# A change to a kernel

A Trainium2 kernel in Tile for eight cores. Each change is traced through the code before it is run; then its result is given, and at the end why.

## The inputs

From the reference program:

~~~python
D_MODEL = 1024
BATCH = 1
SEQ = 1024
DEPTH = 1
D_MIX = D_MODEL
ATTN_HEADS = 8
ATTN_KV_HEADS = 2
ATTN_HEAD_DIM = 64
ATTN_GROUP = ATTN_HEADS // ATTN_KV_HEADS
WINDOW = 128
BLOCK = 128
N_BUCKETS = 32
MAX_DISTANCE = 128
GDN_HEADS = 4
GDN_HEAD_DIM = 128
CONV_K = 5
CHUNK = 64
N_DIR = 2
D_FF = 4 * D_MODEL
EPS = 1e-6
ATTN_Q = ATTN_HEADS * ATTN_HEAD_DIM
ATTN_KV = ATTN_KV_HEADS * ATTN_HEAD_DIM
GDN_W = GDN_HEADS * GDN_HEAD_DIM
D_IN = ATTN_Q + 2 * ATTN_KV + 4 * GDN_W + 2 * N_DIR * GDN_HEADS
SPLIT_POINTS = (ATTN_Q,
                ATTN_Q + ATTN_KV,
                ATTN_Q + 2 * ATTN_KV,
                ATTN_Q + 2 * ATTN_KV + 3 * GDN_W,
                ATTN_Q + 2 * ATTN_KV + 4 * GDN_W,
                ATTN_Q + 2 * ATTN_KV + 4 * GDN_W + N_DIR * GDN_HEADS)
kernel_name = "hymba_swa_gdn_relu2_encoder"
_drawn_inputs = setup_float32
def setup_float32(seed: int = 0) -> dict:
    key = jax.random.key(0)
    ks = jax.random.split(key, 16)
    nrm = lambda k, shape, scale: jax.random.normal(k, shape, dtype=jnp.float32) * scale
    gain = lambda k, shape: 1.0 + 0.02 * jax.random.normal(k, shape, dtype=jnp.float32)
    dt = jnp.exp(jax.random.uniform(ks[7], (DEPTH, N_DIR, GDN_HEADS), minval=math.log(1e-3), maxval=math.log(1e-1)))
    return {
        "x": nrm(ks[0], (BATCH, SEQ, D_MODEL), 1.0),
        "norm_mix_w": gain(ks[1], (DEPTH, D_MODEL)),
        "w_in": nrm(ks[2], (DEPTH, D_MODEL, D_IN), D_MODEL ** -0.5),
        "rel_bias": nrm(ks[3], (N_BUCKETS, ATTN_HEADS), 0.5),
        "attn_sink": nrm(ks[4], (DEPTH, ATTN_HEADS), 1.0),
        "conv_w": nrm(ks[5], (DEPTH, CONV_K, 3 * GDN_W), CONV_K ** -0.5),
        "gdn_a_log": jnp.log(jax.random.uniform(ks[6], (DEPTH, N_DIR, GDN_HEADS), minval=1.0, maxval=16.0)),
        "gdn_dt_bias": dt + jnp.log(-jnp.expm1(-dt)),
        "gdn_norm_w": gain(ks[8], (DEPTH, GDN_HEAD_DIM)),
        "w_out": nrm(ks[9], (DEPTH, D_MIX, D_MODEL), D_MIX ** -0.5),
        "norm_ffn_w": gain(ks[10], (DEPTH, D_MODEL)),
        "w_ffn_in": nrm(ks[11], (DEPTH, D_MODEL, D_FF), D_MODEL ** -0.5),
        "w_ffn_out": nrm(ks[12], (DEPTH, D_FF, D_MODEL), D_FF ** -0.5),
        "norm_final_w": gain(ks[13], (D_MODEL,)),
    }
def setup_float32(seed=0):
    import zlib
    import numpy as np
    out = dict(_drawn_inputs(seed))
    spreads = {}
    factors = {'norm_mix_w': 3.943,
     'attn_sink': 64.0,
     'gdn_norm_w': 6.504,
     'norm_ffn_w': 11.493,
     'norm_final_w': 20.031,
     'rel_bias': 3.047}
    for name, (base, spread) in spreads.items():
        noise = np.random.default_rng([zlib.crc32(name.encode()), seed]).standard_normal(out[name].shape)
        drawn = base * np.exp(spread * noise) if base else spread * noise
        out[name] = __import__('jax').numpy.asarray(drawn.astype(out[name].dtype))
    for name, factor in factors.items():
        out[name] = (out[name] * factor).astype(out[name].dtype)
    return out
def setup_inputs():
    return {k: jnp.asarray(v).astype(jnp.bfloat16) for k, v in setup_float32(0).items()}
~~~

## The kernel

This version passes the check below. Parts that the changes do not touch are left out, as marked.

~~~python
import contextlib
import math
import ml_dtypes
import numpy as np
import concourse.bass as bass
from concourse import mybir
from concourse.libnrt import PhysicalAddress, get_dma_mask_from_physical, logical_to_physical_core_id
BF = mybir.dt.bfloat16
F32 = mybir.dt.float32
ALU = mybir.AluOpType
AF = mybir.ActivationFunctionType
AX = mybir.AxisListType
NEG = -1.0e30
EPS = 1e-6
def input_shard_spec():
    return {}
def _buckets(rel):
    nb, max_exact = 16, 8
    base = np.where(rel > 0, nb, 0)
    n = np.abs(rel)
    lr = np.log(np.maximum(n, 1).astype(np.float32) / np.float32(max_exact)) / np.float32(math.log(128 / max_exact))
    large = np.minimum(max_exact + (lr.astype(np.float32) * np.float32(nb - max_exact)).astype(np.int32), nb - 1)
    return base + np.where(n < max_exact, n, large)
# ... lines 24 to 58 left out
def _route(arm, rank):
    phys = logical_to_physical_core_id(arm.logical - arm.logical % 8 + rank, arm.node_id_4) % 128
    pa = PhysicalAddress.from_phys(phys)
    return dict(pid=pa.pnc, routing_id=pa.rid, dma_engine_mask=get_dma_mask_from_physical(int(arm) % 128, phys))
def _engines(arm, src_rank, dst_rank):
    ph = [logical_to_physical_core_id(arm.logical - arm.logical % 8 + r, arm.node_id_4) % 128 for r in (src_rank, dst_rank)]
    return bin(get_dma_mask_from_physical(ph[0], ph[1])).count("1")
def kernel(tc, ins, outs):
    nc = tc.nc
    sp, act, dve, pe, pool = nc.sync, nc.scalar, nc.vector, nc.tensor, nc.gpsimd
    ca_np, cb1_np, cb2_np, oh_np, pm_np = _tables()
    ca_d = nc.inline_tensor(ca_np, name="tab_ca")
# ... lines 71 to 74 left out
    hdram = nc.dram_tensor("hankel_rows", [8, 512], BF)
    POOL = [mybir.EngineType.Pool]
# ... lines 77 to 83 left out
    d_a = act.partition_id() % 2
    h_g = pool.partition_id() // 2
    x_in = ins["x"][0]
    w_in = ins["w_in"][0].rearrange("(k p) n -> p k n", p=128)
# ... lines 88 to 91 left out
    with tc.sbuf_pool(name="sb", bufs=1) as sb, tc.psum_pool(name="ps", bufs=1) as psp:
        def ps(tag="c"):
            return psp.tile([128, 512], F32, name="ps_" + tag, tag=tag, bufs=2)
        def psf():
            return ps("f")
        def t(shape, dt=BF, name=None, tag=None, bufs=1):
            return sb.tile(shape, dt, name=name, tag=tag or name, bufs=bufs)
        def t2(shape, dt=BF, name=None):
            return t(shape, dt, name, "s2", S2)
        def t8(shape, name):
            return t(shape, BF, name, "s8", S8)
        def r4(ap, a=4):
            return ap.rearrange("p (a b) -> p a b", a=a)
        def ch(ap, i):
            return ap[:, i * 128:(i + 1) * 128]
        def fl(ap):
            return ap.rearrange("p a b -> p (a b)")
        def bc(ap, n=128):
            return ap.unsqueeze(2).to_broadcast([128, ap.shape[1], n])
# ... lines 111 to 118 left out
        dve.memset(xT[:, :, 0:128], 0.0)
        pj = t([128, 3, 516], name="pj", tag="s4", bufs=4)
        dve.memset(pj[:, :, 0:2], 0.0)
        W = {(hf, li): t([128, 4, 128], name=f"W{hf}_{li}") for hf in range(2) for li in range(5)}
        for hf in range(2):
            for li in range(5):
                pool.memset(W[hf, li][:], 0.0)
        W[0, 5] = t([128, 4, 64], name="W0_5")
        W[1, 5] = t([128, 4, 64], name="W1_5")
# ... lines 128 to 132 left out
        def load_x(b):
            dst = xh[:, b, :] if b < 4 else x4[:]
            sp.dma_start(out=dst, in_=x_in[bass.ds((b + d_sp * (7 - 2 * b)) * 128, 128), :])
        wq = t8([128, 3, 8, 128], "wqkv")
        def load_wq(j):
            sp.dma_start(out=wq[:, j], in_=w_in[:, :, bass.ds(768 + j * 512 + h_sp * 128, 128)])
# ... lines 139 to 141 left out
        P_, I_, PERM, JP = ca[:, 0:128], ca[:, 128:256], ca[:, 256:261], ca[:, 264:392]
# ... lines 143 to 163 left out
        J_ = cb2[:, 1152:1280]
        MK2 = [cb1[:, 1024:1152], cb2[:, 1024:1152]]
        MB = [[cbx[:, 128 + i * 128:256 + i * 128] for i in range(7)] for cbx in (cb1, cb2)]
# ... lines 167 to 183 left out
        qkv_o = t([128, 3, 512], name="qkv_o")
        k_r = t([128, 512], name="k_r")
        vq_r = t([128, 2, 512], name="vq_r")
        gs_o = t([128, 8], F32, name="gs_o")
# ... lines 188 to 190 left out
        es = contextlib.ExitStack()
        cc = es.enter_context(tc.collective(replica_groups=[list(range(8))], shared_outs=[k_r[:], vq_r[:], gs_r[:], recv[:]], sems=4))
        sem_g, sem_k, sem_v, sem_a = cc.sems
        def pair_send(dst, srcs, sem):
            for arm in tc.SwitchCoreId(POOL):
                route = _route(arm, (arm.logical % 8) ^ 1)
                cc.remote_dma(dst, srcs, remote_sem=sem, **route)
                cc.wait_inc(sem, _engines(arm, (arm.logical % 8) ^ 1, arm.logical % 8), acquire=[dst], expected_ns=2500)
        vcol = t([128, 32], F32, name="vcol")
        NMW, NFW, GNW, CW = vcol[:, 0:8], vcol[:, 8:16], vcol[:, 16:17], vcol[:, 17:32]
# ... lines 201 to 207 left out
        def x_stats(b):
            xb = xh[:, b, :] if b < 4 else x4[:]
            jk = t2([128, 1024], name="junk")
            act.activation(jk[:, 0:576], xb[:, 0:576], AF.Square, scale=1.0 / 32, accum_out=ssx[:, b:b + 1])
            dve.scalar_tensor_tensor(out=jk[:, 576:1024], in0=xb[:, 576:1024], scalar=1.0 / 1024, in1=xb[:, 576:1024],
                                     op0=ALU.mult, op1=ALU.mult, accum_out=ssx[:, 5 + b:6 + b])
        def x_rstd(lo, hi):
            dve.tensor_tensor(out=rsx[:, lo:hi], in0=ssx[:, lo:hi], in1=ssx[:, 5 + lo:5 + hi], op=ALU.add)
            act.activation(rsx[:, lo:hi], rsx[:, lo:hi], AF.Ln, bias=epsb[:, 0:1])
            act.activation(rsb[:, lo:hi], rsx[:, lo:hi], AF.Exp, scale=-0.5)
        def x_rows(lo, hi):
            pr = psf()
            n = (hi - lo) * 128
            for b in range(lo, hi):
                pe.matmul(ch(pr, b - lo), rsb[:, b:b + 1].to_broadcast([128, 128]), P_, start=True, stop=True)
            pe.matmul(pr[:, n:n + hi - lo], P_, rsb[:, lo:hi], start=True, stop=True)
            act.copy(rrow[:, 128 + lo * 128:128 + hi * 128], pr[:, 0:n])
            dve.tensor_copy(rct[:, 1 + lo:1 + hi], pr[:, n:n + hi - lo])
        def x_step(b):
            xb = xh[:, b, :] if b < 4 else x4[:]
            pts = []
            for q in range(2):
                pt = ps("ab"[q])
                pts.append(pt)
                for i in range(4):
                    k = q * 4 + i
                    pe.matmul(pt[:, i * 128:(i + 1) * 128], xb[:, k * 128:(k + 1) * 128], P_, start=True, stop=True)
            act.copy(xT[:, 0:4, 128 + b * 128:256 + b * 128], r4(pts[0][:]))
            dve.tensor_copy(xT[:, 4:8, 128 + b * 128:256 + b * 128], r4(pts[1][:]))
        def warm(n, pw=None):
            for _ in range(n):
                pe.matmul((pw or pwm)[:], ones_b[:], ones_b[:].unsqueeze(1).to_broadcast([128, 4, 128]), start=True, stop=True)
        def after(b_, a_):
            tc.add_manual_dep(b_.ins, a_.ins.name, mybir.DependencyInfo(mybir.DependencyClass.NoSync, mybir.DependencyReason.DATA), reason="activation table order")
        def proj(j, c0, c1, pp):
            for k in range(8):
                pe.matmul(pp, wq[:, j, k, :], xT[:, k, 128 + c0:128 + c1], start=(k == 0), stop=(k == 7))
        cdiag = t([128, 3, 5, 128], name="cdiag", tag="s4", bufs=4)
        def make_cdiag(j, eng):
            eng.tensor_tensor(out=cdiag[:, j], in0=I_.unsqueeze(1).to_broadcast([128, 5, 128]),
                              in1=CW[:, j * 5:j * 5 + 5].unsqueeze(2).to_broadcast([128, 5, 128]), op=ALU.mult)
        def conv_mm(j, pp):
            for i, tap in enumerate((0, 1, 2, 3, 4)):
                pe.matmul(pp[:], cdiag[:, j, tap, :], pj[:, j, tap:tap + 512], start=(i == 0), stop=(i == 4))
        def conv_silu(j, pp, split=False):
            th = t([128, 512], F32, name="th", bufs=2)
            for c_ in ((slice(0, 256), slice(256, 512)) if split else (slice(0, 512),)):
                act.activation(th[:, c_], pp[:, c_], AF.Tanh, scale=0.5)
                dve.scalar_tensor_tensor(out=qkv_o[:, j, c_], in0=th[:, c_], scalar=1.0, in1=pp[:, c_], op0=ALU.add, op1=ALU.mult)
        def conv(j, pp):
            conv_mm(j, pp)
            conv_silu(j, pp)
        ngg = [t([128, 4], F32, name=f"ngg{i}") for i in range(2)]
        beta = [t([128, 4], F32, name=f"beta{i}") for i in range(2)]
        UB = [cb1[:, 0:128], cb2[:, 0:128]]
        gc = [t([128, 8], F32, name=f"gc{i}") for i in range(2)]
# ... lines 264 to 266 left out
        def split_g(f):
            dve.tensor_scalar(out=gh[f][:], in0=ngg[f][:], scalar1=-1.0, scalar2=None, op0=ALU.mult)
            dve.scalar_tensor_tensor(out=gl[f][:], in0=ngg[f][:], scalar=-1.0, in1=gh[f][:], op0=ALU.mult, op1=ALU.subtract)
# ... lines 270 to 272 left out
        skb = [t([128, 4], F32, name=f"skb{i}") for i in range(2)]
        rkb = [t([128, 4], F32, name=f"rkb{i}") for i in range(2)]
        rq = [t([128, 4], F32, name=f"rq{i}") for i in range(2)]
        ssk = [t([128, 8], F32, name=f"ssk{i}") for i in range(2)]
        E1 = t([128, 2, 4, 128], F32, name="E1", tag="s4", bufs=4)
        E2 = t([128, 2, 4, 128], F32, name="E2", tag="s4", bufs=4)
        kbvb = t([128, 2, 4, 256], name="kbvb", tag="s4", bufs=4)
        nwu = t([128, 2, 4, 256], name="nwu", tag="s4", bufs=4)
        kd = t2([128, 2, 4, 128], name="kd")
        qkT = t2([128, 2, 4, 128], name="qkT")
        Fm = t2([128, 2, 4, 128], name="Fm")
        RQ = t2([128, 2, 4, 128], name="RQ")
        qe = t2([128, 2, 4, 128], name="qe")
        An = [t([128, 4, 128], name=f"An{i}") for i in range(2)]
        X = [t([128, 4, 128], name=f"X{i}") for i in range(2)]
        XT = [t([128, 4, 128], name=f"XT{i}") for i in range(2)]
        kT = [qkv_o[:, 1], k_r[:]]
        vT = [qkv_o[:, 2], vq_r[:, 0]]
        qT = [qkv_o[:, 0], vq_r[:, 1]]
        ebs = [None, None]
        def gate_mm(f):
            pg = psf()
            for lhs, o in ((UB[f], pg[:, 0:4]), (ones_b[:], pg[:, 4:8])):
                pe.matmul(o, lhs, gh[f][:], start=True, stop=False)
                pe.matmul(o, lhs, gl[f][:], start=False, stop=True)
            return pg
        def gate_fin(f, pg):
            dve.tensor_scalar(out=gcn[f][:], in0=pg[:, 0:4], scalar1=-1.0, scalar2=None, op0=ALU.mult)
            dve.tensor_copy(gc[f][:], pg[:, 0:8])
            dve.tensor_tensor(out=ekd[f][:], in0=gc[f][:, 4:8], in1=gc[f][:, 0:4], op=ALU.subtract)
            act.activation(egc[f][:], gc[f][:], AF.Exp)
        def make_G(f):
            pG = ps()
            for i in range(4):
                g_mm(f, i, ch(pG, i), True)
            return pG
        def g_mm(f, i, o, last):
            pe.matmul(o, gh[f][:, i:i + 1].to_broadcast([128, 128]), UB[f], start=True, stop=False)
            pe.matmul(o, gl[f][:, i:i + 1].to_broadcast([128, 128]), UB[f], start=False, stop=last)
        def make_E1(f, pG):
            d1 = t([128, 512], F32, name="dd", tag="th", bufs=2)
            for i in range(4):
                if i % 2 == 0 or f == 1:
                    act.activation(ch(d1, i), ch(pG, i), AF.Relu, bias=gcn[f][:, i:i + 1])
                else:
                    dve.tensor_scalar(out=ch(d1, i), in0=ch(pG, i), scalar1=gcn[f][:, i:i + 1], scalar2=0.0, op0=ALU.add, op1=ALU.max)
            act.activation(fl(E1[:, f, 0:2]), d1[:, 0:256], AF.Exp, scale=-1.0)
            act.activation(fl(E1[:, f, 2:4]), d1[:, 256:512], AF.Exp, scale=-1.0)
            eb = t([128, 512], name="eb", bufs=2)
            act.activation(eb[:], pG[:], AF.Exp)
            ebs[f] = eb
        def make_E2(f):
            act.activation(ekd[f][:], ekd[f][:], AF.Exp)
            pG2 = ps()
            for i in range(4):
                g_mm(f, i, ch(pG2, i), False)
                pe.matmul(ch(pG2, i), I_, MK2[f], start=False, stop=True)
            for i in range(4):
                act.activation(E2[:, f, i, :], ch(pG2, i), AF.Exp, bias=gcn[f][:, i:i + 1])
        def pre_A1(f, sq):
            pss = ps()
            for i in range(4):
                pe.matmul(pss[:, i:i + 1], ch(sq, i), ones_b[:, 0:1], start=True, stop=True)
            pk = ps()
            for i in range(4):
                pe.matmul(ch(pk, i), ch(kT[f], i), ch(kT[f], i), start=True, stop=True)
            dve.tensor_scalar(out=ssk[f][:, 0:4], in0=pss[:, 0:4], scalar1=4 * EPS, scalar2=None, op0=ALU.add)
            dve.reciprocal(nbr[f][:], ssk[f][:, 0:4])
            dve.scalar_tensor_tensor(out=nbr[f][:], in0=nbr[f][:], scalar=-1.0, in1=beta[f][:], op0=ALU.mult, op1=ALU.mult)
            for i in range(4):
                dve.scalar_tensor_tensor(out=An[f][:, i, :], in0=ch(pk, i), scalar=nbr[f][:, i:i + 1], in1=E1[:, f, i, :], op0=ALU.mult, op1=ALU.mult)
        def pre_A2(f):
            m1 = t([128, 4, 128], name="m1", bufs=1)
            dve.tensor_tensor(out=m1[:], in0=An[f][:], in1=MB[f][0].unsqueeze(1).to_broadcast([128, 4, 128]), op=ALU.mult)
            px = ps()
            for i in range(4):
                pe.matmul(ch(px, i), I_, I_, start=True, stop=False)
                pe.matmul(ch(px, i), m1[:, i, :], I_, start=False, stop=True)
            dve.tensor_tensor(out=X[f][:], in0=m1[:], in1=I_.unsqueeze(1).to_broadcast([128, 4, 128]), op=ALU.add)
            act.copy(fl(XT[f][:]), px[:])
            dve.tensor_tensor(out=skb[f][:], in0=nbr[f][:], in1=egc[f][:, 0:4], op=ALU.mult)
        def half(ap, b, o):
            return ap.rearrange("p (q two b) -> p q two b", two=2, b=b)[:, :, o, :]
        LV = (2, 4, 8, 16, 32, 64)
        def level_w(f, li):
            b = LV[li]
            od = 1 - f
            pw = ps("ab"[f])
            for i in range(4):
                o = pw[:, i * 64:(i + 1) * 64].rearrange("p (q b) -> p q b", b=b)
                pe.matmul(o, An[f][:, i, :], half(XT[f][:, i, :], b, od), start=True, stop=True)
            Wt = W[f, li]
            if b < 64:
                dst = half(fl(Wt[:]), b, od)
            else:
                dst = fl(Wt[:]).rearrange("p (q b) -> p q b", b=b)
            mk = half(MB[f][li + 1], b, od)
            nq = 64 // b
            dve.tensor_tensor(out=dst.rearrange("p (a q) b -> p a q b", a=4), in0=pw[:, 0:256].rearrange("p (a q b) -> p a q b", a=4, b=b),
                              in1=mk.unsqueeze(1).to_broadcast([128, 4, nq, b]), op=ALU.mult)
        def level_x(f, li):
            b = LV[li]
            od = 1 - f
            Wt = W[f, li]
            pz = ps("ab"[f])
            for i in range(4):
                o = pz[:, i * 64:(i + 1) * 64].rearrange("p (q b) -> p q b", b=b)
                w_odd = half(Wt[:, i, :], b, od) if b < 64 else Wt[:, i, :].rearrange("p (q b) -> p q b", b=b)
                pe.matmul(o, X[f][:, i, :], w_odd, start=True, stop=True)
            xo = half(fl(XT[f][:]), b, od)
            dve.tensor_tensor(out=xo, in0=pz[:, 0:256].rearrange("p (q b) -> p q b", b=b), in1=xo, op=ALU.add)
            if b < 64:
                for i in range(4):
                    o = pz[:, 256 + i * 64:256 + (i + 1) * 64].rearrange("p (q b) -> p q b", b=b)
                    pe.matmul(o, I_, half(X[f][:, i, :], b, f), start=True, stop=False)
                    pe.matmul(o, Wt[:, i, :], half(X[f][:, i, :], b, f), start=False, stop=True)
                act.copy(half(fl(X[f][:]), b, f), pz[:, 256:512].rearrange("p (q b) -> p q b", b=b))
        def k_side(f):
            pk = ps()
            for i in range(4):
                pe.matmul(ch(pk, i), ch(kT[f], i), I_, start=True, stop=True)
            dve.tensor_tensor(out=kbvb[:, f, :, 0:128], in0=r4(pk[:]), in1=bc(skb[f][:]), op=ALU.mult)
            for i in range(4):
                act.activation(kd[:, f, i, :], ch(pk, i), AF.Copy, scale=ekd[f][:, i:i + 1])
        def v_side(f):
            pv = ps()
            for i in range(4):
                pe.matmul(ch(pv, i), ch(vT[f], i), I_, start=True, stop=True)
            for i in range(4):
                act.activation(kbvb[:, f, i, 128:256], ch(pv, i), AF.Copy, scale=rkb[f][:, i:i + 1])
        def q_side(f):
            pq = ps()
            for i in range(4):
                pe.matmul(ch(pq, i), ch(kT[f], i), ch(qT[f], i), start=True, stop=True)
            dve.tensor_tensor(out=qkT[:, f], in0=r4(pq[:]), in1=E2[:, f], op=ALU.mult)
            dve.tensor_tensor(out=fl(qe[:, f]), in0=ebs[f][:], in1=qT[f], op=ALU.mult)
        def q_sq(f):
            sq = t([128, 512], name="sqk", bufs=2)
            pool.tensor_tensor(out=sq[:], in0=qT[f], in1=qT[f], op=ALU.mult)
            pss = ps()
            for i in range(4):
                pe.matmul(pss[:, i:i + 1], ch(sq, i), ones_b[:, 0:1], start=True, stop=True)
            dve.tensor_scalar(out=ssk[f][:, 4:8], in0=pss[:, 0:4], scalar1=4 * EPS, scalar2=None, op0=ALU.add)
        def rscales(f):
            pool.tensor_tensor(out=rkb[f][:], in0=ssk[f][:, 0:4], in1=nhalf[:], op=ALU.pow)
            pool.tensor_tensor(out=rq[f][:], in0=ssk[f][:, 4:8], in1=nhalf[:], op=ALU.pow)
            dve.scalar_tensor_tensor(out=rkb[f][:], in0=rkb[f][:], scalar=0.5, in1=beta[f][:], op0=ALU.mult, op1=ALU.mult)
            pool.tensor_scalar(out=rq[f][:], in0=rq[f][:], scalar1=128.0 ** -0.5, scalar2=None, op0=ALU.mult)
        def post_T(f):
            for c2 in range(2):
                pn = ps()
                for i in range(2):
                    n = c2 * 2 + i
                    pe.matmul(pn[:, i * 256:(i + 1) * 256], XT[f][:, n, :], kbvb[:, f, n, :], start=True, stop=True)
                dst = nwu[:, f, c2 * 2:c2 * 2 + 2, :]
                if c2 == f:
                    act.copy(dst, r4(pn[:], 2))
                else:
                    dve.tensor_copy(dst, r4(pn[:], 2))
        def post_F(f):
            pf = ps()
            pr = ps()
            order = range(4) if f == 0 else range(3, -1, -1)
            for i in order:
                pe.matmul(ch(pf, i), nwu[:, f, i, 0:128], kd[:, f, i, :], start=True, stop=True)
            for i in order:
                pe.matmul(ch(pr, i), nwu[:, f, i, 0:128], qkT[:, f, i, :], start=True, stop=True)
            act.copy(fl(Fm[:, f]), pf[:])
            dve.tensor_tensor(out=fl(RQ[:, f]), in0=pr[:], in1=fl(qe[:, f]), op=ALU.add)
        S32 = t([128, 128], F32, name="S32")
        scan_state = {"S": None}
        def scan(n):
            f, i = (0, n) if n < 4 else (1, 7 - n)
            S_bf = scan_state["S"]
            if n < 7:
                pst = ps("a")
                pe.matmul(pst[:, 0:128], kd[:, f, i, :], nwu[:, f, i, 128:256], start=True, stop=(n == 0))
                if n > 0:
                    pe.matmul(pst[:, 0:128], Fm[:, f, i, :], S_bf[:], start=False, stop=True)
                S_new = t([128, 128], name="S_bf", bufs=3)
                if n == 0:
                    dve.tensor_copy(S_new[:], pst[:, 0:128])
                    dve.tensor_copy(S32[:], pst[:, 0:128])
                else:
                    eg = egc[f][:, 4 + i:5 + i]
                    dve.scalar_tensor_tensor(out=S_new[:], in0=S32[:], scalar=eg, in1=pst[:, 0:128], op0=ALU.mult, op1=ALU.add)
                    dve.scalar_tensor_tensor(out=S32[:], in0=S32[:], scalar=eg, in1=pst[:, 0:128], op0=ALU.mult, op1=ALU.add)
                scan_state["S"] = S_new
            po = ps()
            pe.matmul(po[:, 0:128], qkT[:, f, i, :], nwu[:, f, i, 128:256], start=True, stop=(n == 0))
            if n > 0:
                pe.matmul(po[:, 0:128], RQ[:, f, i, :], S_bf[:], start=False, stop=True)
            slot = 2 * n + d_a if n < 4 else 2 * (7 - n) + 1 - d_a
            dst = send[:, bass.ds(slot, 1), :].rearrange("p o f -> p (o f)")
            act.activation(dst, po[:, 0:128], AF.Copy, scale=rq[f][:, i:i + 1])
        front = tc.manual_schedule(engines={mybir.EngineType.PE, mybir.EngineType.Activation, mybir.EngineType.DVE})
        front.__enter__()
        pv = psf()
        pe.matmul(pv[:, 0:8], nmv[:, :], I_[0:8, 0:8], start=True, stop=True)
        for j in range(3):
            pe.matmul(pv[:, 8 + j * 5:13 + j * 5], cwv[:, j, :], PERM[0:5, :], start=True, stop=True)
        pk0 = ps()
        pk1 = ps()
        for b in range(5):
            x_stats(b)
            if b == 0:
                act.copy(vcol[:, 0:8], pv[:, 0:8])
                dve.tensor_copy(CW, pv[:, 8:23])
                pool.tensor_tensor(out=wq[:, 1], in0=wq[:, 1], in1=bc(NMW), op=ALU.mult)
                make_cdiag(1, pool)
                for j in (2, 0):
                    pool.tensor_tensor(out=wq[:, j], in0=wq[:, j], in1=bc(NMW), op=ALU.mult)
                    make_cdiag(j, pool)
            if b == 4:
                x_rstd(0, 5)
            x_step(b)
            warm((2, 2, 1, 0, 0)[b])
            if b == 3:
                proj(1, 0, 256, pk0[:, 0:256])
# ... lines 492 to 507 left out
        act.activation(ealog[:], gal[:, 0:2], AF.Exp)
        pw2 = ps("b")
        warm(3, pw2)
        dve.tensor_tensor(out=pj[:, 1, 2:258], in0=pk0[:, 0:256], in1=rrow[:, 128:384], op=ALU.mult)
        dve.tensor_tensor(out=pj[:, 1, 258:516], in0=pk1[:, 0:258], in1=rrow[:, 384:642], op=ALU.mult)
        pab = psf()
        for n in range(4):
            for k in range(8):
                pe.matmul(pab[:, n * 4:n * 4 + 4], xT[:, k, 128 + n * 128:256 + n * 128], wab[:, k, :], start=(k == 0), stop=(k == 7))
        warm(2, pw2)
        pabn = t([128, 4, 4], F32, name="pabn")
        dve.tensor_tensor(out=pabn[:], in0=pab[:, 0:16].rearrange("p (n c) -> p c n", c=4), in1=rct[:, 1:5].unsqueeze(1).to_broadcast([128, 4, 4]), op=ALU.mult)
        pab3 = pabn[:]
        ga = t([128, 2, 4], F32, name="ga")
        ge = t([128, 2, 4], F32, name="ge")
        be = t([128, 2, 4], F32, name="be")
        dve.tensor_tensor(out=ga[:], in0=pab3[:, 0:2, :], in1=gal[:, 2:4].unsqueeze(2).to_broadcast([128, 2, 4]), op=ALU.add)
        act.activation(be[:], pab3[:, 2:4, :], AF.Exp, scale=-1.0)
        act.activation(ge[:], ga[:], AF.Abs)
        act.activation(ge[:], ge[:], AF.Exp, scale=-1.0)
        act.activation(ge[:], ge[:], AF.Ln, bias=1.0)
        act.preload_act_table_set("exp_and_others")
        dve.tensor_scalar(out=be[:], in0=be[:], scalar1=1.0, scalar2=None, op0=ALU.add)
        dve.reciprocal(be[:], be[:])
        dve.tensor_copy(beta[0][:], be[:, 0])
        dve.tensor_copy(gs_o[:, 4:8], be[:, 1])
        dve.scalar_tensor_tensor(out=ge[:], in0=ga[:], scalar=0.0, in1=ge[:], op0=ALU.max, op1=ALU.add)
        dve.tensor_scalar(out=ngg[0][:], in0=ge[:, 0], scalar1=ealog[:, 0:1], scalar2=None, op0=ALU.mult)
        split_g(0)
        dve.tensor_scalar(out=gs_o[:, 0:4], in0=ge[:, 1], scalar1=ealog[:, 1:2], scalar2=None, op0=ALU.mult)
        pair_send(gs_r[:], gs_o[:], sem_g)
        ppk = ps()
        conv_mm(1, ppk)
        pg0 = gate_mm(0)
        pG0 = make_G(0)
        B = {}
        ph = psf()
        pe.matmul(ph[0:8, :], rb[:], oh[:], start=True, stop=True)
        ppv = psf()
        proj(2, 0, 512, ppv[:])
        pph = ps("a")
        proj(2, 512, 514, pph[:, 0:2])
        gate_fin(0, pg0)
        conv_silu(1, ppk, split=True)
        make_E1(0, pG0)
        hv = t([8, 512], name="hv")
        act.copy(hv[:], ph[0:8, :])
        sp.dma_start(out=hdram[:, :], in_=hv[:])
        H = t([128, 8, 384], name="H", tag="s6", bufs=2)
        for h in range(8):
            sp.dma_start(out=H[:, h], in_=bass.AP(hdram, h * 512, [[1, 128], [1, 384]]))
        pool.tensor_scalar(out=H[:, :, 0:128], in0=H[:, :, 0:128], scalar1=pm[:, 0:1], scalar2=None, op0=ALU.add)
        B["H"] = H
        sqk = t([128, 512], name="sqk", bufs=2)
        dve.tensor_tensor(out=sqk[:], in0=qkv_o[:, 1], in1=qkv_o[:, 1], op=ALU.mult)
        pair_send(k_r[:], qkv_o[:, 1], sem_k)
        pre_A1(0, sqk)
        pre_A2(0)
        dve.tensor_tensor(out=pj[:, 2, 2:514], in0=ppv[:], in1=rrow[:, 128:640], op=ALU.mult)
        dve.tensor_tensor(out=pj[:, 2, 514:516], in0=pph[:, 0:2], in1=rrow[:, 640:642], op=ALU.mult)
        xw = t([128, 8, 384], name="xw", tag="s6", bufs=2)
        rw = t([128, 384], name="rw")
        rwin = t([128, 4], F32, name="rwin")
        def make_xw():
            for k in range(8):
                (pool if k < 2 else dve).tensor_scalar(out=xw[:, k, :], in0=xT[:, k, bass.ds((h_g if k < 2 else h_v) * 128, 384)], scalar1=NMW[:, k:k + 1], scalar2=None, op0=ALU.mult)
            dve.tensor_copy(rw[:], rrow[:, bass.ds(h_v * 128, 384)])
            dve.tensor_copy(rwin[:, 0:3], rct[:, bass.ds(h_v, 3)])
            dve.tensor_scalar(out=rwin[:, 3:4], in0=rwin[:, 1:2], scalar1=0.5, scalar2=None, op0=ALU.mult)
        units = []
        pend = [None]
        def F(n):
            for _ in range(n):
                if not units:
                    if pend[0]:
                        pend[0]()
                        pend[0] = None
                    return
                a, b = units.pop(0)
                if a == "flush":
                    if pend[0]:
                        pend[0]()
                    pend[0] = None
                    if b:
                        b()
                    continue
                if a:
                    a()
                if pend[0]:
                    pend[0]()
                pend[0] = b
        def xown():
            B["xown"] = t2([128, 1024], name="xown")
            dve.tensor_copy(B["xown"][:], xh[:, bass.ds(h_v, 1), :].rearrange("p o f -> p (o f)"))
        def u_z(kk):
            def a():
                if kk == 0:
                    B["pz"] = ps("b")
                for k in (2 * kk, 2 * kk + 1):
                    pe.matmul(B["pz"][:], xw[:, k, 128:256], wz[:, k, :], start=(k == 0), stop=(k == 7))
            def b():
                tz = t2([128, 512], F32, name="tz")
                act.activation(tz[:], B["pz"][:], AF.Tanh, scale=rwin[:, 3:4])
                sz = t2([128, 512], name="sz")
                B["sz"] = sz
                dve.scalar_tensor_tensor(out=sz[:], in0=tz[:], scalar=1.0, in1=B["pz"][:], op0=ALU.add, op1=ALU.mult)
            units.append((a, b if kk == 3 else None))
        def u_qproj(part):
            def a():
                if part == 0:
                    B["pp"] = psf()
                for k in (2 * part, 2 * part + 1):
                    pe.matmul(B["pp"][:], wq[:, 0, k, :], xT[:, k, 128:640], start=(k == 0), stop=(k == 7))
            def b():
                dve.tensor_tensor(out=pj[:, 0, 2:514], in0=B["pp"][:], in1=rrow[:, 128:640], op=ALU.mult)
            units.append((a, b if part == 3 else None))
        def u_qhalo():
            def a():
                B["pp2"] = psf()
                proj(0, 512, 514, B["pp2"][:, 0:2])
            def b():
                dve.tensor_tensor(out=pj[:, 0, 514:516], in0=B["pp2"][:, 0:2], in1=rrow[:, 640:642], op=ALU.mult)
            units.append((a, b))
        def u_conv(j, part):
            def a():
                if part == 0:
                    B["pc"] = psf()
                for tap in ((0, 1), (2, 3, 4))[part]:
                    pe.matmul(B["pc"][:], cdiag[:, j, tap, :], pj[:, j, tap:tap + 512], start=(tap == 0), stop=(tap == 4))
            def b():
                conv_silu(j, B["pc"])
                pair_send(vq_r[:, 0 if j == 2 else 1], qkv_o[:, j], sem_v)
            units.append((a, b if part == 1 else None))
# ... lines 641 to 643 left out
        nsk = t([128, 8], F32, name="nsk")
        pool.tensor_scalar(out=nsk[:], in0=gsc[:, 16:24], scalar1=-1.0, scalar2=None, op0=ALU.mult)
        def wa(k):
            return wah[k // 4][:, k % 4]
        def u_qa(j, part):
            def a():
                if j == 0 and part == 0:
                    B["pq"] = psf()
                for k in range(part * 4, part * 4 + 4):
                    for g in range(2):
                        hh = g * 4 + j
                        pe.matmul(B["pq"][g * 64:g * 64 + 64, j * 128:(j + 1) * 128], wa(k)[:, hh * 64:(hh + 1) * 64], xw[:, k, 255:127:-1],
                                  start=(k == 0), stop=(k == 7))
            def b():
                dve.scalar_tensor_tensor(out=qa[:], in0=r4(B["pq"][:]), scalar=0.125, in1=rw[:, 255:127:-1].unsqueeze(1).to_broadcast([128, 4, 128]),
                                         op0=ALU.mult, op1=ALU.mult)
            units.append((a, b if (j == 3 and part == 1) else None))
        def u_ka(part):
            def a():
                if part == 0:
                    B["pk"] = psf()
                for k in range(part * 2, part * 2 + 2):
                    pe.matmul(B["pk"][:, 0:384], wa(k)[:, 512:640], xw[:, k, :], start=(k == 0), stop=(k == 7))
            units.append((a, (lambda: dve.tensor_tensor(out=ka[:], in0=B["pk"][:, 0:384], in1=rw[:], op=ALU.mult)) if part == 3 else None))
        def u_va(s, part):
            def a():
                if s == 0 and part == 0:
                    B["pv"] = ps("b")
                for k in range(part * 4, part * 4 + 4):
                    pe.matmul(B["pv"][:, s * 128:(s + 1) * 128], xw[:, k, s * 128:(s + 1) * 128], wa(k)[:, 640:768], start=(k == 0), stop=(k == 7))
            def b():
                for i in range(3):
                    act.activation(va[:, i], B["pv"][:, i * 128:(i + 1) * 128].rearrange("p (g f) -> p g f", g=2), AF.Copy, scale=rwin[:, i:i + 1])
            units.append((a, b if s == 2 and part == 1 else None))
# ... lines 678 to 681 left out
        def S_score(h):
            g, j = h // 4, h % 4
            pS = psf()
            pe.matmul(pS[:, 0:384], qa[g * 64:g * 64 + 64, j, :], ka[g * 64:g * 64 + 64, :], start=True, stop=True)
            Sn = t([128, 384], F32, name="Sn", tag="th", bufs=2)
            dve.tensor_tensor_reduce(out=Sn[:], in0=pS[:, 0:384], in1=B["H"][:, h, :], scale=-1.0, scalar=nsk[:, h:h + 1], op0=ALU.add, op1=ALU.min, accum_out=mneg[:, h:h + 1])
            heads[h] = [pS, Sn, None]
        def S_exp(h):
            P = t([128, 384], name="P", bufs=2)
            act.activation(P[:], heads[h][1][:], AF.Exp, scale=-1.0, bias=mneg[:, h:h + 1], accum_out=den[:, h:h + 1])
            heads[h][2] = P
        def S_tr(h):
            pt, _, P = heads[h]
            for s_ in range(3):
                pe.matmul(ch(pt, s_), ch(P, s_), I_, start=True, stop=True)
            if h % 2 == 0:
                act.copy(B["pT"][:, h, 0:384], pt[:, 0:384])
            else:
                dve.tensor_copy(B["pT"][:, h, 0:384], pt[:, 0:384])
        hs = [0]
        def HS():
            n = hs[0]
            hs[0] += 1
            if 0 <= n - 1 < 8:
                S_exp(n - 1)
            if 0 <= n < 8:
                S_score(n)
            if 0 <= n - 1 < 8:
                S_tr(n - 1)
        def u_pv(g):
            pO = ps("b")
            for j in range(4):
                for s_ in range(3):
                    pe.matmul(pO[:, j * 64:(j + 1) * 64], ch(B["pT"][:, g * 4 + j], s_), va[:, s_, g, :], start=(s_ == 0), stop=(s_ == 2))
            hs = slice(g * 4, g * 4 + 4)
            dve.tensor_tensor(out=esk[:, hs], in0=gsc[:, 16 + g * 4:20 + g * 4], in1=mneg[:, hs], op=ALU.add)
            act.activation(esk[:, hs], esk[:, hs], AF.Exp)
            dve.tensor_tensor(out=den[:, hs], in0=den[:, hs], in1=esk[:, hs], op=ALU.add)
            dve.reciprocal(den[:, hs], den[:, hs])
            dve.tensor_tensor(out=B["mix"][:, g * 256:(g + 1) * 256].rearrange("p (j f) -> p j f", f=64),
                              in0=pO[:, 0:256].rearrange("p (j f) -> p j f", f=64), in1=den[:, hs].unsqueeze(2).to_broadcast([128, 4, 64]), op=ALU.mult)
        def u_mixT():
            cell = {}
            def a():
                pt = ps("b")
                cell["p"] = pt
                for i in range(4):
                    pe.matmul(ch(pt, i), ch(B["mix"], i), JP, start=True, stop=True)
            def b():
                B["mixT"] = t2([128, 8, 128], name="mixT")
                dve.tensor_copy(fl(B["mixT"][:, 0:4, :]), cell["p"][:])
            units.append((a, b))
        wo = [t8([128, 4, 1024], f"wo{i}") for i in range(2)]
        def u_res(q):
            def a():
                ph = psf()
                B["ph%d" % q] = ph
                for i in range(4):
                    d = q * 4 + i
                    pe.matmul(ch(ph, i), B["xown"][:, d * 128:(d + 1) * 128], I_, start=(i == 0), stop=False)
                    for f in range(4):
                        pe.matmul(ch(ph, i), wo[0][:, f, d * 128:(d + 1) * 128], B["mixT"][:, f, :], start=False, stop=False)
            units.append((a, None))
        for i in range(2):
            for k in range(4):
                for q in range(2):
                    sp.dma_start(out=wo[i][:, k, q * 512:(q + 1) * 512], in_=w_out[:, i * 4 + k, q * 512:(q + 1) * 512])
        w1 = []
        def load_w1(i):
            w1.append(t8([128, 8, 512], f"w1_{i}"))
            for k in range(8):
                sp.dma_start(out=w1[i][:, k], in_=w1_in[:, k, i * 512:(i + 1) * 512])
        w2 = []
        def load_w2(i):
            w2.append(t8([128, 8, 512], f"w2_{i}"))
            if i < 4:
                for k in range(8):
                    sp.dma_start(out=w2[i][:, k], in_=w2_in[:, i * 8 + k, 0:512])
            else:
                q, kk = (i - 4) // 2, (i % 2) * 16
                w2v = w2[i][:].rearrange("p k (two n) -> p (k two) n", two=2)
                for k in range(0, 16, 2):
                    sp.dma_start(out=w2v[:, k:k + 2], in_=w2_in[:, kk + k:kk + k + 2, 512 + q * 256:768 + q * 256])
        for p_ in range(2):
            u_conv(2, p_)
        for p_ in range(4):
            u_qproj(p_)
        u_qhalo()
        for p_ in range(4):
            u_ka(p_)
        for p_ in range(2):
            u_conv(0, p_)
        for j in range(4):
            for p_ in range(2):
                u_qa(j, p_)
        for sc in range(3):
            for p_ in range(2):
                u_va(sc, p_)
        for kk in range(4):
            u_z(kk)
        def sides1(f):
            make_E2(f)
            k_side(f)
        def sides2(f):
            q_sq(f)
            rscales(f)
            v_side(f)
            q_side(f)
        def pair(la, lb, n=1):
            level_w(0, la)
            F(n)
            level_w(1, lb)
            F(n)
            level_x(0, la)
            F(n)
            level_x(1, lb)
            F(n)
        dve.tensor_copy(ngg[1][:], gs_r[:, 0:4])
        dve.tensor_copy(beta[1][:], gs_r[:, 4:8])
        split_g(1)
        gate_fin(1, gate_mm(1))
        make_E1(1, make_G(1))
        level_w(0, 0)
        F(1)
        level_x(0, 0)
        F(1)
        make_xw()
        xown()
        level_w(0, 1)
        F(2)
        level_x(0, 1)
        F(2)
        sqr = t([128, 512], name="sqk", bufs=2)
        dve.tensor_tensor(out=sqr[:], in0=k_r[:], in1=k_r[:], op=ALU.mult)
        level_w(0, 2)
        pre_A1(1, sqr)
        level_x(0, 2)
        F(2)
        level_w(0, 3)
        pre_A2(1)
        F(2)
        level_x(0, 3)
        F(2)
        pair(4, 0)
        sides1(0)
        pair(5, 1)
        sides2(0)
        level_w(1, 2)
        F(1)
        post_T(0)
        level_x(1, 2)
        F(2)
        post_F(0)
        level_w(1, 3)
        B["pT"] = t8([128, 8, 512], "pT")
        B["mix"] = t2([128, 512], name="mix")
        HS()
        scan(0)
        level_x(1, 3)
        HS()
        sides1(1)
        scan(1)
        level_w(1, 4)
        HS()
        level_x(1, 4)
        scan(2)
        sides2(1)
        level_w(1, 5)
        HS()
        level_x(1, 5)
        scan(3)
        HS()
        post_T(1)
        F(3)
        post_F(1)
        HS()
        F(3)
        scan(4)
        HS()
        u_pv(0)
        F(2)
        scan(5)
        HS()
        F(3)
        scan(6)
        HS()
        scan(7)
        front.__exit__(None, None, None)
        cc.remote_dma_broadcast_einops(recv[:], send[:], remote_sem=sem_a, rearrange="R p S f -> S p R f")
        cc.wait_inc(sem_a, 16, acquire=[recv[:]])
        es.close()
        for i in range(8):
            load_w1(i)
        F(len(units) + 1)
        u_pv(1)
        u_mixT()
        units.append(("flush", None))
        for q in range(2):
            u_res(q)
        F(len(units) + 1)
        pfv = ps()
        pe.matmul(pfv[:, 0:9], fnv[:, :], I_[0:9, 0:9], start=True, stop=True)
        dve.tensor_copy(vcol[:, 8:17], pfv[:, 0:9])
        rv = recv[:].rearrange("p (h d) f -> p h d f", d=2)
        og = t2([128, 4, 128], name="og")
        dve.tensor_tensor(out=og[:], in0=rv[:, :, 0, :], in1=rv[:, :, 1, :], op=ALU.add)
        so = t([128, 4], F32, name="so")
        jo = t2([128, 512], F32, name="jo")
        for h in range(4):
            if h < 2:
                act.activation(ch(jo, h), og[:, h, :], AF.Square, accum_out=so[:, h:h + 1])
            else:
                dve.scalar_tensor_tensor(out=ch(jo, h), in0=og[:, h, :], scalar=1.0, in1=og[:, h, :], op0=ALU.mult, op1=ALU.mult, accum_out=so[:, h:h + 1])
        osz = t2([128, 4, 128], name="osz")
        dve.tensor_tensor(out=osz[:], in0=og[:], in1=r4(B["sz"][:]), op=ALU.mult)
        dve.tensor_scalar(out=so[:], in0=so[:], scalar1=1.0 / 128, scalar2=EPS, op0=ALU.mult, op1=ALU.add)
        pool.tensor_tensor(out=so[:], in0=so[:], in1=nhalf[:], op=ALU.pow)
        mixg = t2([128, 4, 128], name="mixg")
        dve.scalar_tensor_tensor(out=mixg[:], in0=osz[:], scalar=rwin[:, 3:4], in1=bc(so[:]), op0=ALU.mult, op1=ALU.mult)
        pt = ps()
        for i in range(4):
            pe.matmul(ch(pt, i), mixg[:, i, :], P_, start=True, stop=True)
        mixT = B["mixT"]
        act.activation(fl(mixT[:, 4:8, :]), pt[:], AF.Copy, scale=GNW[:, 0:1])
        hTn = t2([128, 8, 128], name="hTn")
        hTf = t2([128, 8, 128], name="hTf")
        for q in range(2):
            ph = B["ph%d" % q]
            for i in range(4):
                d = q * 4 + i
                for f in range(4):
                    pe.matmul(ch(ph, i), wo[1][:, f, d * 128:(d + 1) * 128], mixT[:, 4 + f, :], start=False, stop=(f == 3 and i == 3))
            dve.tensor_tensor(out=hTn[:, q * 4:q * 4 + 4, :], in0=r4(ph[:]), in1=bc(NFW[:, q * 4:q * 4 + 4]), op=ALU.mult)
            act.copy(fl(hTf[:, q * 4:q * 4 + 4, :]), ph[:])
        every = t([128, 8, 1024], name="every", tag="s16")
        nfb = t2([128, 1024], name="nfb")
        sp.dma_start(out=nfb[:], in_=ins["norm_final_w"][:].partition_broadcast(128))
        mine = t2([128, 1024], name="mine")
        u = t8([128, 32, 128], "u")
        hres = t([128, 1024], F32, name="hres", tag="s4", bufs=4)
        sh = t([128, 4], F32, name="sh")
        for m in range(8):
            pu = ps("ab"[m % 2])
# ... lines 925 to 928 left out
            act.activation(rl[:], pu[:], AF.Relu)
            dve.tensor_tensor(out=fl(u[:, m * 4:m * 4 + 4, :]), in0=rl[:], in1=pu[:], op=ALU.mult)
            if m == 0:
                for q in range(2):
# ... lines 933 to 941 left out
            load_w2(m)
        y = t([128, 1024], F32, name="y", tag="s4", bufs=4)
        sy = t([128, 4], F32, name="sy")
        def w2t(q, k):
            if q == 0:
                return w2[k // 8][:, k % 8, :]
            return w2[2 + q * 2 + k // 16][:].rearrange("p k (two n) -> p (k two) n", two=2)[:, k % 16, :]
        groups = [slice(0, 512), slice(512, 768), slice(768, 1024)]
        for q, c_ in enumerate(groups):
# ... lines 951 to 957 left out
            if q == 1:
                dve.tensor_scalar(out=sy[:, 3:4], in0=sy[:, 0:1], scalar1=sy[:, 1:2], scalar2=EPS, op0=ALU.add, op1=ALU.add)
            (dve if q == 2 else pool).tensor_tensor(out=y[:, c_], in0=y[:, c_], in1=nfb[:, c_], op=ALU.mult)
        dve.tensor_tensor(out=sy[:, 2:3], in0=sy[:, 2:3], in1=sy[:, 3:4], op=ALU.add)
        pool.tensor_tensor(out=sy[:, 2:3], in0=sy[:, 2:3], in1=nhalf[:, 0:1], op=ALU.pow)
        act.activation(mine[:, 0:512], y[:, 0:512], AF.Copy, scale=sy[:, 2:3])
        dve.tensor_scalar(out=mine[:, 512:1024], in0=y[:, 512:1024], scalar1=sy[:, 2:3], scalar2=None, op0=ALU.mult)
# ... lines 965 to 980 left out
~~~

## The check

Each version is built for the chip and then run in the instruction-level simulator with its race detector on. The run must end, and the outputs must be finite and agree with the reference within bounds. A version can fail by a data race, a semaphore race, a deadlock, NaN or inf, wrong values, a read of memory that it has not written, or a refusal by the build. The simulator fills memory that was never written with NaN and refuses most reads of bytes that still belong to an earlier tile. Tile gives a tile its slot at its first write; tiles of one tag take their slots in the order in which the code first writes them, while other ready work may be reordered; a deadlock over slots is found when the kernel is built.

## Change 1, to the kernel above

~~~diff
--- before.py
+++ after.py
@@ -333,9 +333,13 @@
             pss = ps()
             for i in range(4):
                 pe.matmul(pss[:, i:i + 1], ch(sq, i), ones_b[:, 0:1], start=True, stop=True)
+            if f == 0:
+                warm(1, pw2)
             pk = ps()
             for i in range(4):
                 pe.matmul(ch(pk, i), ch(kT[f], i), ch(kT[f], i), start=True, stop=True)
+            if f == 0:
+                warm(7, pw2)
             dve.tensor_scalar(out=ssk[f][:, 0:4], in0=pss[:, 0:4], scalar1=4 * EPS, scalar2=None, op0=ALU.add)
             dve.reciprocal(nbr[f][:], ssk[f][:, 0:4])
             dve.scalar_tensor_tensor(out=nbr[f][:], in0=nbr[f][:], scalar=-1.0, in1=beta[f][:], op0=ALU.mult, op1=ALU.mult)
@@ -405,7 +409,7 @@
             for i in range(4):
                 pe.matmul(ch(pq, i), ch(kT[f], i), ch(qT[f], i), start=True, stop=True)
             dve.tensor_tensor(out=qkT[:, f], in0=r4(pq[:]), in1=E2[:, f], op=ALU.mult)
-            dve.tensor_tensor(out=fl(qe[:, f]), in0=ebs[f][:], in1=qT[f], op=ALU.mult)
+            pool.tensor_tensor(out=fl(qe[:, f]), in0=ebs[f][:], in1=qT[f], op=ALU.mult)
         def q_sq(f):
             sq = t([128, 512], name="sqk", bufs=2)
             pool.tensor_tensor(out=sq[:], in0=qT[f], in1=qT[f], op=ALU.mult)
@@ -416,7 +420,8 @@
         def rscales(f):
             pool.tensor_tensor(out=rkb[f][:], in0=ssk[f][:, 0:4], in1=nhalf[:], op=ALU.pow)
             pool.tensor_tensor(out=rq[f][:], in0=ssk[f][:, 4:8], in1=nhalf[:], op=ALU.pow)
-            dve.scalar_tensor_tensor(out=rkb[f][:], in0=rkb[f][:], scalar=0.5, in1=beta[f][:], op0=ALU.mult, op1=ALU.mult)
+            pool.tensor_tensor(out=rkb[f][:], in0=rkb[f][:], in1=beta[f][:], op=ALU.mult)
+            pool.tensor_scalar(out=rkb[f][:], in0=rkb[f][:], scalar1=0.5, scalar2=None, op0=ALU.mult)
             pool.tensor_scalar(out=rq[f][:], in0=rq[f][:], scalar1=128.0 ** -0.5, scalar2=None, op0=ALU.mult)
         def post_T(f):
             for c2 in range(2):
@@ -563,6 +568,7 @@
         pair_send(k_r[:], qkv_o[:, 1], sem_k)
         pre_A1(0, sqk)
         pre_A2(0)
+        front.__exit__(None, None, None)
         dve.tensor_tensor(out=pj[:, 2, 2:514], in0=ppv[:], in1=rrow[:, 128:640], op=ALU.mult)
         dve.tensor_tensor(out=pj[:, 2, 514:516], in0=pph[:, 0:2], in1=rrow[:, 640:642], op=ALU.mult)
         xw = t([128, 8, 384], name="xw", tag="s6", bufs=2)
@@ -801,72 +807,51 @@
         split_g(1)
         gate_fin(1, gate_mm(1))
         make_E1(1, make_G(1))
-        level_w(0, 0)
-        F(1)
-        level_x(0, 0)
-        F(1)
+        def lev(f, li):
+            level_w(f, li)
+            level_x(f, li)
+        lev(0, 0)
+        lev(0, 1)
+        sqr = t([128, 512], name="sqk", bufs=2)
+        dve.tensor_tensor(out=sqr[:], in0=k_r[:], in1=k_r[:], op=ALU.mult)
+        lev(0, 2)
+        pre_A1(1, sqr)
+        lev(0, 3)
+        pre_A2(1)
+        F(2)
+        lev(1, 0)
+        lev(0, 4)
+        F(5)
+        lev(1, 1)
         make_xw()
         xown()
-        level_w(0, 1)
-        F(2)
-        level_x(0, 1)
-        F(2)
-        sqr = t([128, 512], name="sqk", bufs=2)
-        dve.tensor_tensor(out=sqr[:], in0=k_r[:], in1=k_r[:], op=ALU.mult)
-        level_w(0, 2)
-        pre_A1(1, sqr)
-        level_x(0, 2)
-        F(2)
-        level_w(0, 3)
-        pre_A2(1)
-        F(2)
-        level_x(0, 3)
-        F(2)
-        pair(4, 0)
+        lev(0, 5)
+        F(6)
+        lev(1, 2)
         sides1(0)
-        pair(5, 1)
+        lev(1, 3)
         sides2(0)
-        level_w(1, 2)
-        F(1)
+        lev(1, 4)
         post_T(0)
-        level_x(1, 2)
-        F(2)
+        lev(1, 5)
         post_F(0)
-        level_w(1, 3)
+        sides1(1)
+        sides2(1)
+        for n in range(4):
+            scan(n)
+        F(8)
+        post_T(1)
+        post_F(1)
         B["pT"] = t8([128, 8, 512], "pT")
         B["mix"] = t2([128, 512], name="mix")
-        HS()
-        scan(0)
-        level_x(1, 3)
-        HS()
-        sides1(1)
-        scan(1)
-        level_w(1, 4)
-        HS()
-        level_x(1, 4)
-        scan(2)
-        sides2(1)
-        level_w(1, 5)
-        HS()
-        level_x(1, 5)
-        scan(3)
-        HS()
-        post_T(1)
-        F(3)
-        post_F(1)
-        HS()
-        F(3)
-        scan(4)
-        HS()
+        for n in range(5):
+            HS()
+        F(7)
+        for n in range(4, 8):
+            scan(n)
         u_pv(0)
-        F(2)
-        scan(5)
-        HS()
-        F(3)
-        scan(6)
-        HS()
-        scan(7)
-        front.__exit__(None, None, None)
+        for n in range(4):
+            HS()
         cc.remote_dma_broadcast_einops(recv[:], send[:], remote_sem=sem_a, rearrange="R p S f -> S p R f")
         cc.wait_inc(sem_a, 16, acquire=[recv[:]])
         es.close()
~~~

### Trace

1. Hunks in order.
 - `pre_A1`: `warm(1, pw2)` and `warm(7, pw2)` for f == 0, PSUM tag "b".
 - `q_side`: the `qe` product moves to `pool`, on SBUF tiles `ebs`, `qT`, `qe`.
 - `rscales`: the `rkb` scaling moves to two `pool` instructions.
 - `front.__exit__` moves up to just after `pre_A2(0)`.
 - The tail is rewritten: `lev` replaces split levels, `make_xw`/`xown` move, `F` counts change to 2, 5, 6, 8, 7, the nine `HS()` and eight `scan` calls are regrouped. Touched: `units`, `pend`, PSUM tags "f", "a", "b", "c", tiles `qkv_o`, `vq_r`, `xw`, `qa`, `ka`, `va`, `pT`, semaphores behind `pair_send`.

2. The warm matmuls. `pw2 = ps("b")` runs before `pre_A1(0, sqk)` is called, so the closure finds the name. The bank is one `warm(3, pw2)` and `warm(2, pw2)` already write, with start and stop both set, and no printed line reads it. Later "b" tiles, such as `pv` of `u_va` and that of `level_w(1, ...)`, are written after the last warm. All writers before release are on one engine. Nothing wrong here.

3. The Pool moves. The Trainium skill says GpSimd cannot access PSUM. `ebs[f]` is `eb`, an SBUF tile from `t(...)`; `qT` is `qkv_o[:, 0]` or `vq_r[:, 1]`, also SBUF; `qe` is a `t2` tile. `rkb` and `beta` are fp32 SBUF tiles [128, 4]. The product 0.5 * rkb * beta is unchanged in value. Legal operands, given that the values they read exist.

4. The early exit from the manual schedule. Afterwards PE, ACT and DVE work may be reordered by the scheduler, with dependencies kept from the code order. What a read sees is therefore decided by which writes precede it in the code. That makes the order of `F` calls decisive.

5. Mechanism of `F`. Each trip pops (a, b), calls `a()`, then calls the previous `pend[0]`, then stores b. So the b of the last popped unit stays pending until another `F` call. Unit list in append order: conv(2) 2, qproj 4, qhalo 1, ka 4, conv(0) 2, qa 8, va 6, z 4: 31 in all. Lines 641-643 and 678-681 are left out; a hidden append there would stand ahead of these and only make each unit come later.

6. Hand run of the new counts.
 - `F(2)` after `pre_A2(1)`: conv(2) parts 0 and 1; pending is conv(2)'s b.
 - `F(5)`: qproj 0 runs, then conv(2)'s b (`conv_silu(2)` and `pair_send` of v); qproj 1 to 3; qhalo's a, then qproj's b; pending is qhalo's b.
 - `make_xw()` then comes before any `u_ka`, so `xw` is written before its first reader.
 - `F(6)`: ka 0, then qhalo's b; ka 1, 2, 3; conv(0) part 0, then ka's b writing `ka`; conv(0) part 1. Six popped. Pending is conv(0)'s b.

 Thirteen units are popped, and the thirteenth's b has not been called.

7. What is in that b? `conv_silu(j, B["pc"])` with j = 0 writes `qkv_o[:, 0]`, and `pair_send(vq_r[:, 1], qkv_o[:, 0], sem_v)` fills `vq_r[:, 1]` on the peer and holds the local `wait_inc`. Question: does any `F` run before q is used? The lines that follow are `lev(1, 2)`, `sides1(0)`, `lev(1, 3)`, `sides2(0)`. None calls `F`; only the old `pair` and the old bare calls did. `sides2(0)` calls `q_sq(0)`: `pool.tensor_tensor(out=sq[:], in0=qT[f], in1=qT[f], op=ALU.mult)`, with `qT[0] = qkv_o[:, 0]`. The next `F` is `F(8)`, after `scan(3)`. So `q_sq(0)` reads bytes that no earlier printed line wrote: `conv_silu(1)` and `conv_silu(2)` fill indices 1 and 2 only. In the previous order 20 units had been popped before `sides2(0)`, so conv(0)'s b was already called. The read precedes its write in the code, so a later write can only be held behind the read.

8. The same hole continues. `q_side(0)` multiplies `kT` by `qT[0]` and forms `qe` from it. `sides2(1)` reads `vq_r[:, 1]` before the `pair_send` for q and thus before its `wait_inc`; both lie in the pending b. A race with the peer's arriving write is conceivable there, but it comes later than the `qkv_o[:, 0]` read. `scan(0)` to `scan(3)` consume `qkT`, `RQ` and `rq` built from these bytes.

9. `F(8)`: qa 0's a, then conv(0)'s b at last; the other seven qa units follow. The eighth, j = 3 part 1, carries the b that writes `qa`; it is left pending. Then `post_T(1)`, `post_F(1)` and five `HS()` run with no `F` between. The first `HS()` calls `S_score(0)`: `pe.matmul(pS[:, 0:384], qa[g * 64:g * 64 + 64, j, :], ...)`. The only printed write of `qa` is that pending b, reached in `F(7)` after the fifth `HS()`. So heads 0 to 4 are scored from a `qa` that has never been written in any part. A second, independent instance of the same fault.

10. Could PSUM slots deadlock instead? `pq` keeps one "f" slot until its b, and `pS` of each head needs another. `S_score(1)` is written before `S_tr(0)` in the code. `S_tr(0)` works in head 0's existing `pS` and does not depend on `S_score(1)`, so with the manual schedule ended it may go first and free that slot. No forced cycle shows through this tag. How the builder treats a read of the wholly unwritten `qa` is not shown.

11. The remaining regrouping. `HS` runs 5 + 4 = 9 times, as before. After five, `S_tr(3)` is done, so heads 0 to 3 of `pT` are written before `u_pv(0)`. `F(7)` pops va 6 and z 0, and z 0's trip calls va's b, so `va` is written before `u_pv(0)`. `scan` goes 0 to 7 in order, with `post_F(1)` before `scan(4)`. `send` is complete before the broadcast. These hold.

12. Weighing. Two reads before any write are certain in the code order: `qkv_o[:, 0]` in `q_sq(0)` and `qa` in `S_score(0)`. No schedule repairs them, since the later writes must follow the reads. Since unwritten memory is filled with NaN, the first read could be reported as NaN rather than as an unwritten read; the `qa` case, a tile with no write at all before that read, points at the unwritten read itself. The race on `vq_r[:, 1]` ranks lower. Forecast: the version should fail on a read of memory not yet written, with NaN as the next likeliest label and a build-time stall over `qa` third.

Verdict before the run: it reads memory that it has not written, or goes out of bounds (chance of passing: 3 in 100).

### Result

The version read memory that it had not written, or went out of bounds.

~~~text
concourse.bass_interp.WorkerFailure: Worker process crashed during simulation: 7 (exit code 1)
Worker 7 raised RuntimeError: Attempt to read data for sbuf tensor qkv_o_209 (id: 40) accessed memory that's uninitialized
~~~

## Trying a fix

Step 7: the refused read of `qkv_o_209` on worker 7 is `q_sq(0)` on `qkv_o[:, 0]`; conv(0)'s b is unit 13's, and 2 + 5 + 6 stops there. A fourteenth trip calls it, and lets `F(8)` also call the `qa` b of step 9.

~~~diff
--- before.py
+++ after.py
@@ -827,5 +827,5 @@
         xown()
         lev(0, 5)
-        F(6)
+        F(7)
         lev(1, 2)
         sides1(0)
~~~

`F(7)` makes fourteen trips, so the q result and its send precede `sides2(0)`. `F(8)` then ends on the first `u_va` unit and calls the `qa` b before `HS()`. The new costs are `pq` held longer in tag "f" and `pv` held over five `HS()` in tag "b"; both tags keep a free slot where needed. The main remaining risk is a race from the early `front.__exit__`, hidden so far. Chance of passing: 80 in 100.

The patched version passed the check.

The run confirms that a fourteenth trip before `sides2(0)` clears both unwritten reads; the patched version was not run on a chip. It does not show which read was refused: the cause says `q_sq(0)`, but the message names only the tensor, and `q_side(0)` reads the same bytes. The patch cures the fault and takes back nothing of the change. By the printed code, `F(1)` just before `sides2(0)` would also put that write before its reads; it was not run.

## Why change 1 failed

The rule is that the simulator refuses most reads of bytes that no earlier instruction wrote, and the message shows this one refused. `F` calls a unit's `b` only on the following trip. The earlier kernel had popped 20 units before `sides2(0)`, so that `b` had run.

A chip would be harmed too: by the code, the products take stale SBUF bytes and q is computed too late.

The trace in hindsight. The forecast before the first run was right, and steps 6 and 7 decided it. The message settles step 12's doubt between NaN and an unwritten read.

Step 9's second fault, `qa` unwritten at `S_score(0)`, is not the one that the failing run reported. In the patched version `F(8)` pops the seven remaining qa units and va's first, so qa's `b` runs. `F(7)` after the fifth `HS()` then takes the five remaining va units and two z units, so va's `b` still precedes `u_pv(0)`; the last two z units and z's `b` wait for `F(len(units) + 1)`. Step 8's early `vq_r[:, 1]` read also goes, since q's `pair_send` now stands before `sides2(1)`. Step 5 allowed for an unseen `units.append` in the left-out lines: one there could only make these units come later.

To carry over. When the counts or places of calls to a deferred-work queue such as `F` change, count pops up to each reader and check that its producer's callback has run, which here takes one pop more than the producer's last unit.
